# A change to a kernel

A Trainium2 kernel in Tile for eight cores. Each change is traced through the code before it is run; then its result is given, and at the end why.

## The inputs

From the reference program:

~~~python
D_MODEL = 1024
BATCH = 1
SEQ = 256
DEPTH = 2
N_MIXERS = 2
N_A_LAYERS = (DEPTH + 1) // 2
N_B_LAYERS = DEPTH // 2
N_VRES = max(N_B_LAYERS - 1, 0)
D_FF = 2816
CHUNK = 128
D_SGU = 2 * D_MODEL
SGU_GROUPS = 16
SGU_GROUP_DIM = D_SGU // SGU_GROUPS
RWKV_HEAD = 64
RWKV_HEADS = D_MODEL // RWKV_HEAD
DECAY_LORA = 64
AAA_LORA = 64
MV_LORA = 32
GATE_LORA = 160
GN_EPS = 64e-5
LN_EPS = 1e-5
DN_ALPHA = (2 * DEPTH) ** 0.25
DN_BETA = (8 * DEPTH) ** -0.25
kernel_name = "hybrid_sgu_rwkv7_macaron_deepnorm"
_first_inputs = setup_float32
_narrow_inputs = setup_float32
~~~

The reference program's inputs, by name, type and shape, before any split over the cores:

~~~text
x: bfloat16 [1, 256, 1024]
ln_g: bfloat16 [2, 3, 1024]
ln_b: bfloat16 [2, 3, 1024]
ffn_w_in: bfloat16 [2, 2, 1024, 5632]
ffn_w_out: bfloat16 [2, 2, 2816, 1024]
sgu_w_in: bfloat16 [1, 1024, 4096]
sgu_b_in: bfloat16 [1, 4096]
sgu_ln_g: bfloat16 [1, 2048]
sgu_ln_b: bfloat16 [1, 2048]
sgu_w_sp: bfloat16 [1, 16, 128, 128]
sgu_b_sp: bfloat16 [1, 16, 128]
sgu_w_out: bfloat16 [1, 2048, 1024]
rwkv_mu: bfloat16 [1, 6, 1024]
rwkv_w_rkv: bfloat16 [1, 3, 1024, 1024]
rwkv_w0: bfloat16 [1, 1024]
rwkv_w1: bfloat16 [1, 1024, 64]
rwkv_w2: bfloat16 [1, 64, 1024]
rwkv_a0: bfloat16 [1, 1024]
rwkv_a1: bfloat16 [1, 1024, 64]
rwkv_a2: bfloat16 [1, 64, 1024]
rwkv_v0: bfloat16 [0, 1024]
rwkv_v1: bfloat16 [0, 1024, 32]
rwkv_v2: bfloat16 [0, 32, 1024]
rwkv_g1: bfloat16 [1, 1024, 160]
rwkv_g2: bfloat16 [1, 160, 1024]
rwkv_k_k: bfloat16 [1, 1024]
rwkv_k_a: bfloat16 [1, 1024]
rwkv_r_k: bfloat16 [1, 16, 64]
rwkv_gn_g: bfloat16 [1, 1024]
rwkv_gn_b: bfloat16 [1, 1024]
rwkv_w_o: bfloat16 [1, 1024, 1024]
~~~

## The kernel

This version passes the check below. Parts that the changes do not touch are left out, as marked.

~~~python
import numpy as np
import ml_dtypes
from concourse import mybir
import concourse.bass as bass
BF = mybir.dt.bfloat16
F32 = mybir.dt.float32
I32 = mybir.dt.int32
ACT = mybir.ActivationFunctionType
OP = mybir.AluOpType
AX = mybir.AxisListType
ALPHA = 4.0 ** 0.25
LN_EPS = 1e-5
GN_EPS = 64e-5
EXPMH = float(np.exp(-0.5))
CORES = ("core_a", "core_b", "hbm")
GROUPS = [list(range(8))]
RSQRT_C = float(np.roots([1.0, -4.2, 7.0, -7.0])[np.argmin(np.abs(np.roots([1.0, -4.2, 7.0, -7.0]).imag))].real)
RSQRT_A = RSQRT_C - 4.2
RSQRT_B = 7.0 / RSQRT_C
RSQRT_GUESS = 1597463007.0 - 2.0 ** 23 * float(np.log2(3.2) / 7.0) - 2.0 ** 31
def input_shard_spec():
    return {
# ... lines 23 to 55 left out
C_EYE, C_HEYE, C_MEAN, C_HEAD, C_IU, C_SU, C_R, C_ONES, C_NEYE = 0, 1, 2, 3, 4, 5, 6, 9, 10
def kernel(tc, ins, outs):
    nc = tc.nc
    out = outs[0] if len(outs[0].shape) == 2 else outs[0][0]
    sb = tc.sbuf_pool(name="persist", bufs=1)
    wk = tc.sbuf_pool(name="work", bufs=2)
    ps = tc.psum_pool(name="psum", bufs=1)
    with sb as P, wk as W, ps as PS:
        _build(tc, nc, ins, out, P, W, PS)
class _Task:
    def __init__(self, gen, t, rank=0):
        self.gen, self.t, self.rank, self.end, self.on, self.eng = gen, t, rank, None, None, None
class _Merge:
    def __init__(self, keep_warm):
        self.live, self.free, self.now, self.keep_warm, self.running = [], {"PE": 1.3}, 0.0, keep_warm, None
        self.room, self.spare, self.scarce = {"mm": 7}, {"mm": list(range(7))}, {}
    def spawn(self, gen, t=None, rank=None):
        task = _Task(gen, self.now if t is None else t, self.running.rank if rank is None else rank)
        self.live.append(task)
        return task
    def rel(self, what, bank=0):
        self.room[what] += 1
        self.spare[what].append(bank)
    def _key(self, task):
        return max(task.t, self.free.get(task.eng, 0.0)), task.rank, task.t
# ... lines 81 to 115 left out
    def _kept(self, task):
        return 1 if task.rank >= 1 and any(k.rank < 1 for k in self.live) else 0
    def _blocked(self, task):
        on = task.on
        if on is None:
            return False
        if isinstance(on, str):
            return self.room[on] <= self._kept(task)
        if on.end is None:
            return True
        task.t, task.on = max(task.t, on.end), None
        return False
def _build(tc, nc, ins, out, P, W, PS):
    V, A, G, T, S = nc.vector, nc.scalar, nc.gpsimd, nc.tensor, nc.sync
    cst = _constants()
    NM = cst.shape[1]
    cdram = nc.inline_tensor(cst.reshape(128, NM * 128), name="consts")
    x_in = ins["x"][0]
    xin = [W.tile([128, 1024], BF, name="xin", tag="xc") for h in range(2)]
    C = P.tile([128, NM, 128], BF, name="C")
    S.dma_start(out=C[:, 0], in_=cdram[:, 0:128])
    A.dma_start(out=xin[0][:], in_=x_in[0:128, :])
    A.dma_start(out=xin[1][:], in_=x_in[128:256, :])
    zeros = P.tile([128, 128], BF, name="zeros")
    G.memset(zeros[:], 0.0)
    mhalf = P.tile([128, 2], F32, name="mhalf")
# ... lines 142 to 144 left out
    w_in = [P.tile([128, 8, 704], BF, name=f"w_in{f}") for f in range(4)]
    w_out = [P.tile([128, 3, 1024], BF, name=f"w_out{f}") for f in range(4)]
    def load_ffn_in(f, n):
        i, j = f // 2, f % 2
        src = ins["ffn_w_in"][i, j].rearrange("(p c) e -> p c e", p=128)
        for cc in range(0, 8, n):
            for g in range(2):
                S.dma_start(out=w_in[f][:, cc:cc + n, g * 352:(g + 1) * 352],
                            in_=src[:, cc:cc + n, bass.ds(pid * 352 + g * 2816, 352)])
    def load_ffn_out(f, eng):
        so = ins["ffn_w_out"][f // 2, f % 2]
        for k, m in ((0, 128), (1, 128), (2, 96)):
            for q in range(2):
                cols = slice(q * 512, (q + 1) * 512)
                eng.dma_start(out=w_out[f][0:m, k, cols], in_=so[k * 128:k * 128 + m, cols])
    load_ffn_in(0, 2)
    load_ffn_out(0, S)
    S.dma_start(out=C[:, 1:3].rearrange("p a b -> p (a b)"), in_=cdram[:, 128:3 * 128])
    lng = P.tile([128, 6, 8], BF, name="lng")
    lnb = P.tile([128, 6, 8], BF, name="lnb")
    for i in range(2):
        S.dma_start(out=lng[:, 3 * i:3 * i + 3], in_=ins["ln_g"][i].rearrange("j (p c) -> p j c", p=128))
        S.dma_start(out=lnb[:, 3 * i:3 * i + 3], in_=ins["ln_b"][i].rearrange("j (p c) -> p j c", p=128))
    su_w = P.tile([128, 8, 512], BF, name="su_w")
    su_o = P.tile([128, 2, 1024], BF, name="su_o")
    src = ins["sgu_w_in"][0].rearrange("(p c) e -> p c e", p=128)
    for g in (1, 0):
        for cc in range(0, 8, 2):
            S.dma_start(out=su_w[:, cc:cc + 2, g * 256:(g + 1) * 256],
                        in_=src[:, cc:cc + 2, bass.ds(pid * 256 + g * 2048, 256)])
    su_bu = P.tile([128, 2], BF, name="su_bu")
    su_bv = P.tile([1, 256], BF, name="su_bv")
    S.dma_start(out=su_bu[:], in_=ins["sgu_b_in"][0:1, bass.ds(pid * 256, 256)].rearrange("o (g p) -> p (o g)", p=128))
    S.dma_start(out=su_bv[:], in_=ins["sgu_b_in"][0:1, bass.ds(pid * 256 + 2048, 256)])
    su_sp = P.tile([128, 2, 128], BF, name="su_sp")
    S.dma_start(out=su_sp[:], in_=ins["sgu_w_sp"][0].rearrange("g t s -> t g s"))
    S.dma_start(out=C[:, 3:5].rearrange("p a b -> p (a b)"), in_=cdram[:, 3 * 128:5 * 128])
    S.dma_start(out=C[:, C_ONES], in_=cdram[:, C_ONES * 128:(C_ONES + 1) * 128])
    su_bsp = P.tile([1, 2, 128], BF, name="su_bsp")
    S.dma_start(out=su_bsp[:], in_=ins["sgu_b_sp"][:])
    su_g = P.tile([128, 2], BF, name="su_g")
    S.dma_start(out=su_g[:], in_=ins["sgu_ln_g"][:].rearrange("o (g p) -> p (o g)", p=128))
    su_lb = P.tile([128, 2, 128], BF, name="su_lb")
    S.dma_start(out=su_lb[:].rearrange("p a b -> p (a b)"), in_=ins["sgu_ln_b"][0].partition_broadcast(128))
# ... lines 189 to 196 left out
    S.dma_start(out=C[:, 5:C_ONES].rearrange("p a b -> p (a b)"), in_=cdram[:, 5 * 128:C_ONES * 128])
    S.dma_start(out=C[:, C_NEYE], in_=cdram[:, C_NEYE * 128:(C_NEYE + 1) * 128])
    rk_w = P.tile([128, 3, 8, 128], BF, name="rk_w")
# ... lines 200 to 203 left out
    l1 = P.tile([128, 8, 288], BF, name="l1")
    src = ins["rwkv_w1"][0].rearrange("(p c) e -> p c e", p=128)
    for q in range(2):
        S.dma_start(out=l1[:, 4 * q:4 * q + 4, 0:64], in_=src[:, 4 * q:4 * q + 4])
    src = ins["rwkv_a1"][0].rearrange("(p c) e -> p c e", p=128)
    for q in range(2):
        S.dma_start(out=l1[:, 4 * q:4 * q + 4, 64:128], in_=src[:, 4 * q:4 * q + 4])
    src = ins["rwkv_g1"][0].rearrange("(p c) e -> p c e", p=128)
    for q in range(2):
        S.dma_start(out=l1[:, 4 * q:4 * q + 4, 128:288], in_=src[:, 4 * q:4 * q + 4])
    mu = P.tile([128, 6, 8], BF, name="mu")
    for j in range(6):
        S.dma_start(out=mu[:, j], in_=ins["rwkv_mu"][0, j].rearrange("(p c) -> p c", p=128))
    l2 = P.tile([128, 3, 128], BF, name="l2")
    S.dma_start(out=l2[0:64, 0], in_=ins["rwkv_w2"][0])
    S.dma_start(out=l2[64:128, 0], in_=ins["rwkv_a2"][0])
    S.dma_start(out=l2[:, 1], in_=ins["rwkv_g2"][0, 0:128])
    S.dma_start(out=l2[0:32, 2], in_=ins["rwkv_g2"][0, 128:160])
    rv = P.tile([128, 8], BF, name="rv")
    for n, nm in enumerate(["rwkv_w0", "rwkv_a0", "rwkv_k_k", "rwkv_k_a", "rwkv_gn_g", "rwkv_gn_b"]):
        S.dma_start(out=rv[:, n:n + 1], in_=ins[nm][:].rearrange("o (p q) -> p (o q)", p=128))
    S.dma_start(out=rv[:, 6:7], in_=ins["rwkv_r_k"][0].rearrange("h (n q) -> (h n) q", q=1))
    wo = P.tile([128, 1024], BF, name="wo")
    for q in range(2):
        S.dma_start(out=wo[:, q * 512:(q + 1) * 512], in_=ins["rwkv_w_o"][0, :, q * 512:(q + 1) * 512])
    load_ffn_in(3, 1)
    load_ffn_out(3, S)
    NB = 6
    recv = [[P.tile([128, 8, 128], BF, name=f"recv{b}{h}") for h in range(2)] for b in range(2)] * 3
    xg = [[P.tile([128, 8, 8, 16], BF, name=f"xg{b}{h}") for h in range(2)] for b in range(2)] * 3
    stin = [P.tile([128, 2], F32, name=f"stin{h}") for h in range(2)]
    stout = [P.tile([128, 8, 2], F32, name=f"stout{h}") for h in range(2)]
    fin = [P.tile([16, 1024], BF, name=f"fin{h}") for h in range(2)]
    fout = [P.tile([128, 1024], BF, name=f"fout{h}") for h in range(2)]
    xs = [[P.tile([128, 8, 16], BF, name=f"xs{b}{h}") for h in range(2)] for b in range(NB - 1)]
    shared = [t[:] for r in recv[:2] for t in r] + [t[:] for r in xg[:2] for t in r] + [t[:] for t in stout] + [t[:] for t in fout]
    lngf = P.tile([128, 6, 8], F32, name="lngf")
    lnbf = P.tile([128, 6, 8], F32, name="lnbf")
    banks = [PS.tile([128, 512], F32, name=f"mm{i}", tag=f"mm{i}", bufs=1) for i in range(7)]
    owner = {}
    def mmt(shape=(128, 512), dt=F32):
        bank = M.spare["mm"].pop(0)
        flat = banks[bank][0:shape[0]]
        if dt == BF:
            flat = flat.bitcast(BF)
        n = int(np.prod(shape[1:]))
        view = flat[:, 0:n]
        if len(shape) == 3:
            view = view.rearrange("p (a b) -> p a b", b=shape[2])
        elif len(shape) == 4:
            view = view.rearrange("p (a b c) -> p a b c", b=shape[2], c=shape[3])
        owner[id(view)] = (bank, view)
        return view
    def rel(view):
        M.rel("mm", owner.pop(id(view))[0])
    aeye = P.tile([128, 128], F32, name="aeye")
    xres = [P.tile([128, 8, 16], F32, name=f"xres{h}") for h in range(2)]
    xT0 = W.tile([128, 8, 256], BF, name="xT0", tag="xT0", bufs=1)
    def xap(b, h, c):
        return xg[b - 1][h][:, :, c]
    dummy = PS.tile([128, 512], F32, name="dummy", tag="dummy", bufs=1)
    def keep_warm(n):
        for _ in range(n):
            T.matmul(dummy[:, 0:128], zeros[:], zeros[:], start=True, stop=True)
    M = _Merge(keep_warm)
    eb = C[:, C_EYE].unsqueeze(1).to_broadcast([128, 2, 128])
    def x_transpose(h):
        pt = []
# ... lines 272 to 278 left out
        xh = xT0[:, :, h * 128:(h + 1) * 128]
        yield M.now + 0.1
        V.tensor_copy(xh[:, 0:4], pt[0])
        rel(pt[0])
        A.copy(xh[:, 4:8], pt[1])
        rel(pt[1])
        hold("ACT", 0.5)
        yield "DVE", 0.35, 0.1
        def residual():
            V.tensor_copy(xres[h][:], xh[:, :, bass.ds(dpid * 16, 16)])
            yield "DVE", 0.2, 0.1
        M.spawn(residual(), rank=h + 0.5)
    def hold(eng, busy):
        M.free[eng] = max(M.free.get(eng, 0.0), M.now) + busy
    def rsqrt(v, shape, tag, fill=()):
        fill = list(fill)
        s = 3.2 ** (1.0 / 7.0)
        y, t, p = (W.tile(shape, F32, name=tag + n, tag=tag + n, bufs=1) for n in "ytp")
        V.tensor_scalar(out=y[:].bitcast(I32), in0=v[:].bitcast(I32), scalar1=-0.5, scalar2=RSQRT_GUESS, op0=OP.mult, op1=OP.add)
        yield "DVE", 0.08, 0.13
        V.tensor_tensor(t[:], y[:], y[:], op=OP.mult)
        if fill:
            fill.pop(0)()
        yield "DVE", 0.08, 0.13
        V.tensor_tensor(t[:], t[:], v[:], op=OP.mult)
        if fill:
            fill.pop(0)()
        yield "DVE", 0.08, 0.13
        V.scalar_tensor_tensor(p[:], t[:], RSQRT_A / s ** 2, t[:], op0=OP.add, op1=OP.mult)
        V.scalar_tensor_tensor(y[:], t[:], -RSQRT_C / s ** 2, y[:], op0=OP.add, op1=OP.mult)
        yield "DVE", 0.16, 0.13
        V.scalar_tensor_tensor(y[:], p[:], RSQRT_B / s ** 4, y[:], op0=OP.add, op1=OP.mult)
        yield "DVE", 0.08, 0.13
        return y
    def pool_rsqrt(v, n, tag):
        y = W.tile([128, n], F32, name=tag, tag=tag, bufs=1)
        G.tensor_tensor(y[:], v[:], mhalf[:, 0:n], op=OP.pow)
        yield "Pool", 0.35 + 0.16 * n, 0.15
        return y
    cc_box = []
    def send(dst, srcap, **kw):
        cc, sems = cc_box
        s = sems.pop()
        inc = cc.remote_dma_broadcast_einops(dst, srcap, remote_sem=s, **kw)
        cc.wait_inc(s, inc, acquire=[dst])
    def reduce_scatter(b, h, po):
        me, M.running.rank = M.running.rank, -2 + h
        part = W.tile([128, 8, 8, 16], BF, name="part", tag=f"part{h}", bufs=1)
        pv = part[:].rearrange("p s c t -> p c s t")
        V.tensor_copy(pv[:, 0:4], po[0].rearrange("p c (s t) -> p c s t", s=8))
        rel(po[0])
        A.copy(pv[:, 4:8], po[1].rearrange("p c (s t) -> p c s t", s=8))
        rel(po[1])
        hold("ACT", 0.5)
        yield "DVE", 0.6, 0.1
        send(recv[b][h][:], part[:].rearrange("p s c t -> p s (c t)"), rearrange="R p S f -> S p R f")
        yield "Pool", 0.05, 0.0
        arrives = M.now + (1.85 if M.now > 45 else 2.4)
        yield "acq", "mm"
        pl = mmt()
        T.matmul(pl[:, 0:128], aeye[:], xres[h][:].rearrange("p c t -> p (c t)"), start=True, stop=False)
        yield "PE", 0.27, 0.0
        yield arrives
        M.running.rank = me
        return pl
    def ln_gather(b, h, scaled, pl):
        me, M.running.rank = M.running.rank, -2 + h
        py = pl[:, 0:128]
        py3 = py.rearrange("p (c t) -> p c t", t=16)
        pst = pl[:, 128:160].rearrange("p (s t) -> p s t", t=16)
        for r in range(8):
            T.matmul(py, C[:, C_HEYE if scaled else C_EYE], recv[b][h][:, r], start=False, stop=r == 7)
        yield "PE", 0.53, 0.2
        yy = W.tile([128, 2, 8, 16], BF, name="yy", tag=f"yy{h}", bufs=1)
        A.activation(yy[:, 1], py3, ACT.Square)
        yield "ACT", 0.16, 0.0
        A.copy(yy[:, 0], py3)
        yield "ACT", 0.16, 0.15
        for c in range(8):
            T.matmul(pst, C[:, C_MEAN], yy[:, :, c], start=c == 0, stop=c == 7)
        yield "PE", 0.22, 0.2
        m2 = W.tile([128, 16], F32, name="m2", tag=f"m2{h}", bufs=1)
        mean = W.tile([128, 16], F32, name="mean", tag=f"mean{h}", bufs=1)
        v = W.tile([128, 16], F32, name="v", tag=f"v{h}", bufs=1)
        y = W.tile([128, 8, 16], F32, name="y", tag=f"y{h}", bufs=1)
        V.tensor_copy(mean[:], pst[:, 0])
        yield "DVE", 0.09, 0.13
        V.tensor_tensor(m2[:], mean[:], mean[:], op=OP.mult)
        yield "DVE", 0.08, 0.13
        V.scalar_tensor_tensor(v[:], pst[:, 1], LN_EPS, m2[:], op0=OP.add, op1=OP.subtract)
        yield "DVE", 0.09, 0.13
        bc = lambda ap: ap.unsqueeze(1).to_broadcast([128, 8, 16])
        gb = lambda ap: ap.unsqueeze(2).to_broadcast([128, 8, 16])
        def centre():
            V.tensor_tensor(y[:], py3, bc(mean[:]), op=OP.subtract)
            rel(pl)
            hold("DVE", 0.2)
        def gain():
            V.tensor_tensor(y[:], y[:], gb(lngf[:, b]), op=OP.mult)
            hold("DVE", 0.2)
        r = yield from rsqrt(v, [128, 16], f"lr{h}", [centre, gain])
        V.tensor_tensor(y[:], y[:], bc(r[:]), op=OP.mult)
        yield "DVE", 0.2, 0.13
        if b < NB - 1:
            V.tensor_tensor(xs[b][h][:], y[:], gb(lnbf[:, b]), op=OP.add)
            yield "DVE", 0.2, 0.1
            send(xg[b][h][:].rearrange("p r c t -> p r (c t)"), xs[b][h][:].rearrange("p c t -> p (c t)"),
                 repeat="R p f -> S p R f")
            def residual():
                V.tensor_tensor(xres[h][:], y[:], gb(lnbf[:, b]), op=OP.add)
                yield "DVE", 0.2, 0.13
            M.spawn(residual(), rank=h + 0.5)
            yield "Pool", 0.05, 1.85 if M.now > 45 else 2.4
            M.running.rank = me
        else:
            yb = W.tile([128, 8, 16], BF, name="yb", tag=f"yb{h}", bufs=1)
            V.tensor_tensor(yb[:], y[:], gb(lnbf[:, b]), op=OP.add)
            yield "DVE", 0.2, 0.1
            pf = []
            for q in range(2):
                yield "acq", "mm"
                pf.append(mmt((16, 4, 128), BF))
                for c in range(4):
                    T.transpose(pf[q][:, c], yb[:, 4 * q + c], C[:, C_EYE])
                yield "PE", 0.25, 0.0
            yield M.now + 0.1
            fv = fin[h][:].rearrange("t (p c) -> t c p", c=8)
            V.tensor_copy(fv[:, 0:4], pf[0])
            rel(pf[0])
            A.copy(fv[:, 4:8], pf[1])
            rel(pf[1])
            yield "DVE", 0.6, 0.1
            send(fout[h][:], fin[h][:], repeat="R t f -> S (R t) f")
            yield "Pool", 0.05, 1.85
            S.dma_start(out=out[h * 128:(h + 1) * 128, :], in_=fout[h][:])
    def out_proj(wtiles, acts, tasks=None):
        if tasks:
            yield tasks[0]
        po = []
        for i in range(2):
            yield "acq", "mm"
            po.append(mmt((128, 4, 128)))
        n = len(acts)
        for k in range(n):
            if tasks:
                yield tasks[k]
            wv = wtiles[k].rearrange("f (p c) -> f c p", c=8)
            for c in range(8):
                T.matmul(po[c // 4][:, c % 4], wv[:, c], acts[k], start=k == 0 and c % 4 == 0, stop=k == n - 1,
                         skip_group_check=True)
                if c % 4 == 3:
                    yield "PE", 0.26, 0.0
        yield "PE", 0.0, 0.2
        return po
    FT = [(0, 128), (128, 128), (256, 96)]
    def ln_params():
        A.mul(aeye[:], C[:, C_EYE], ALPHA)
        V.tensor_copy(lngf[:], lng[:])
        V.tensor_copy(lnbf[:], lnb[:])
        yield "DVE", 0.2, 0.1
    def ffn_first():
        yield 4.4
        M.spawn(ln_params(), 12.5, 4)
        ts = [M.spawn(x_transpose(h), 4.4 + 0.8 * h, h) for h in range(2)]
        def one(h):
            yield ts[h]
            yield "acq", "mm"
            pa = mmt((128, 2, 2, 128))
            yield "acq", "mm"
            pb = mmt((128, 1, 2, 128))
            pg = [pa[:, 0], pa[:, 1], pb[:, 0]]
            for c in range(8):
                yield 6.2 + 1.09 * (c // 2)
                for k, (o, m) in enumerate(FT):
                    for g in range(2):
                        T.matmul(pg[k][0:m, g], w_in[0][:, c, g * 352 + o:g * 352 + o + m],
                                 xT0[:, c, h * 128:(h + 1) * 128],
                                 start=c == 0 and g == 0 and k != 1, stop=c == 7, skip_group_check=True)
                yield "PE", 0.4, 0.0
            yield M.now + 0.2
            M.spawn(half(h, (pg, (None, pa, pb))), rank=h)
        M.spawn(one(0), rank=0)
        yield ts[0]
        M.spawn(one(1), M.now + 0.3, 1)
    def ffn(b, h, f, ready=None):
        hT = W.tile([128, 3, 128], BF, name="hT", tag=f"hT{h}", bufs=1)
        def act(k, m, pg, whole):
            th = W.tile([128, 128], F32, name="th", tag=f"th{h}", bufs=3)
            A.activation(th[0:m], pg[0:m, 0], ACT.Silu)
            yield "ACT", 0.16, 0.15
            V.tensor_tensor(hT[0:m, k], th[0:m], pg[0:m, 1], op=OP.mult)
            if whole is not None:
                rel(whole)
            yield "DVE", 0.2, 0.1
        tasks = []
        if ready:
            tasks = [M.spawn(act(k, m, ready[0][k], ready[1][k])) for k, (o, m) in enumerate(FT)]
        for k, (o, m) in enumerate([] if ready else FT):
            yield "acq", "mm"
            pg = mmt((128, 2, 128))
            for g in range(2):
                for c in range(8):
                    T.matmul(pg[0:m, g], w_in[f][:, c, g * 352 + o:g * 352 + o + m], xap(b, h, c),
                             start=c == 0, stop=c == 7)
                    if c % 4 == 3:
                        yield "PE", 0.26, 0.0
            tasks.append(M.spawn(act(k, m, pg, pg), M.now + 0.2))
        po = yield from out_proj([w_out[f][0:m, k] for k, (o, m) in enumerate(FT)],
                                 [hT[0:m, k] for k, (o, m) in enumerate(FT)], tasks)
        pl = yield from reduce_scatter(b, h, po)
        yield from ln_gather(b, h, True, pl)
    def contiguous(b, h):
        xc = W.tile([128, 8, 129], BF, name="xc", tag=f"xc{h}", bufs=1)
        src = xg[b - 1][h][:].rearrange("p r c t -> p c r t")
        for cp, lo in ((V.tensor_copy, 0), (A.copy, 4)):
            cp(xc[:, lo:lo + 4, 1:129].rearrange("p c (r t) -> p c r t", t=16), src[:, lo:lo + 4])
        return xc
    sug = P.tile([128, 2], F32, name="sug")
    subu = P.tile([128, 2], F32, name="subu")
    suWT = P.tile([128, 2, 128], BF, name="suWT")
    suc = P.tile([128, 2, 128], F32, name="suc")
    ones = C[0:1, C_ONES]
    def sgu_prep():
        V.tensor_scalar(out=sug[:], in0=su_g[:], scalar1=float(np.sqrt(8.0)), scalar2=None, op0=OP.mult)
        V.tensor_copy(subu[:], su_bu[:])
        yield "acq", "mm"
        pt = mmt((128, 2, 128), BF)
        for g in range(2):
            T.transpose(pt[:, g], su_sp[:, g], C[:, C_EYE])
        yield "PE", 0.2, 0.2
        V.tensor_tensor(suWT[:], pt[:], C[:, C_IU].unsqueeze(1).to_broadcast([128, 2, 128]), op=OP.mult)
        rel(pt)
        yield "DVE", 0.33, 0.1
        yield "acq", "mm"
        pc = mmt((128, 2, 128))
        for g in range(2):
            T.matmul(pc[:, g], su_lb[:, g], suWT[:, g], start=True, stop=False)
            T.matmul(pc[:, g], ones, su_bsp[:, g], start=False, stop=True)
        yield "PE", 0.3, 0.2
        V.tensor_copy(suc[:], pc[:])
        rel(pc)
        yield "DVE", 0.33, 0.1
    def sgu(b, h):
        xc = contiguous(b, h)
        yield "DVE", 0.5, 0.1
        yield "acq", "mm"
        pv = mmt((128, 256))
        for c in range(8):
            T.matmul(pv[:], xc[:, c, 1:129], su_w[:, c, 256:512], start=c == 0, stop=False)
            if c % 4 == 3:
                yield "PE", 0.45, 0.0
        T.matmul(pv[:], ones, su_bv[:], start=False, stop=True)
        yield "PE", 0.1, 0.2
        v = W.tile([128, 256], F32, name="sv", tag=f"sv{h}", bufs=1)
        uT = W.tile([128, 2, 128], F32, name="uT", tag=f"uT{h}", bufs=1)
        def stats():
            A.activation(v[:], pv[:], ACT.Gelu)
            rel(pv)
            yield "ACT", 1.5, 0.15
            bs = W.tile([128, 6], F32, name="bs", tag=f"bs{h}", bufs=1)
            V.bn_stats(bs[:], v[:])
            yield "DVE", 0.33, 0.13
            mv = W.tile([128, 2], F32, name="mv", tag=f"mv{h}", bufs=1)
            V.bn_aggr(mv[:], bs[:])
            yield "DVE", 0.1, 0.13
            V.tensor_copy(stin[h][:, 0:1], mv[:, 0:1])
            V.scalar_tensor_tensor(stin[h][:, 1:2], mv[:, 0:1], mv[:, 0:1], mv[:, 1:2], op0=OP.mult, op1=OP.add)
            yield "DVE", 0.2, 0.1
            send(stout[h][:], stin[h][:], repeat="R p f -> S p R f")
            yield "Pool", 0.05, 1.3
            ss = W.tile([128, 2], F32, name="ss", tag=f"ss{h}", bufs=1)
            V.tensor_reduce(ss[:], stout[h][:].rearrange("p r f -> p f r"), axis=AX.X, op=OP.add)
            yield "DVE", 0.1, 0.13
            m2 = W.tile([128, 1], F32, name="sm2", tag=f"sm2{h}", bufs=1)
            vv = W.tile([128, 1], F32, name="svv", tag=f"svv{h}", bufs=1)
            V.scalar_tensor_tensor(m2[:], ss[:, 0:1], 0.125, ss[:, 0:1], op0=OP.mult, op1=OP.mult)
            yield "DVE", 0.08, 0.13
            V.scalar_tensor_tensor(vv[:], ss[:, 1:2], 8.0 * LN_EPS, m2[:], op0=OP.add, op1=OP.subtract)
            V.tensor_scalar(out=ss[:, 0:1], in0=ss[:, 0:1], scalar1=0.125, scalar2=None, op0=OP.mult)
            yield "DVE", 0.15, 0.13
            r = yield from pool_rsqrt(vv, 1, f"sr{h}")
            V.tensor_scalar(out=vn[:].rearrange("p a b -> p (a b)"), in0=v[:], scalar1=ss[:, 0:1], scalar2=r[:, 0:1],
                            op0=OP.subtract, op1=OP.mult)
            yield "DVE", 0.3, 0.1
        vn = W.tile([128, 2, 128], BF, name="vn", tag=f"vn{h}", bufs=1)
        st = M.spawn(stats(), M.now + 0.2)
        for g in range(2):
            yield "acq", "mm"
            pu = mmt((128, 128))
            for c in range(8):
                T.matmul(pu[:], su_w[:, c, g * 128:(g + 1) * 128], xap(b, h, c), start=c == 0, stop=c == 7)
                if c % 4 == 3:
                    yield "PE", 0.26, 0.0
            yield "PE", 0.0, 0.2
            A.activation(uT[:, g], pu[:], ACT.Gelu, bias=subu[:, g:g + 1])
            rel(pu)
            yield "ACT", 0.16, 0.0
        yield st
        um = W.tile([128, 2, 128], BF, name="um", tag=f"um{h}", bufs=1)
        tm = W.tile([128, 2, 128], F32, name="tm", tag=f"tm{h}", bufs=1)
        def mix(g):
            yield "acq", "mm"
            pm = mmt((128, 128))
            T.matmul(pm[:], vn[:, g], suWT[:, g], start=True, stop=True)
            yield "PE", 0.06, 0.2
            V.scalar_tensor_tensor(tm[:, g], pm[:], sug[:, g:g + 1], suc[:, g], op0=OP.mult, op1=OP.add)
            rel(pm)
            yield "DVE", 0.2, 0.13
            V.tensor_tensor(um[:, g], tm[:, g], uT[:, g], op=OP.mult)
            yield "DVE", 0.2, 0.1
        tasks = [M.spawn(mix(g)) for g in range(2)]
        po = yield from out_proj([su_o[:, 0], su_o[:, 1]], [um[:, 0], um[:, 1]], tasks)
        pl = yield from reduce_scatter(b, h, po)
        yield from ln_gather(b, h, False, pl)
    rvf = P.tile([128, 16], F32, name="rvf")
    muf = P.tile([128, 6, 8], F32, name="muf")
    rkA = rk_w
    rkB = P.tile([128, 3, 8, 128], BF, name="rkB")
    lA = l1
    lB = P.tile([128, 8, 288], BF, name="lB")
    def rwkv_prep():
        V.tensor_copy(rvf[:, 0:7], rv[:, 0:7])
        V.tensor_copy(muf[:], mu[:])
        yield "DVE", 0.2, 0.13
        V.tensor_scalar(out=rvf[:, 8:12], in0=rvf[:, 0:4], scalar1=0.5, scalar2=None, op0=OP.mult)
        yield "DVE", 0.1, 0.5
        mcol = lambda j, c: muf[:, j, c:c + 1]
        for j, (lo, hi) in ((3, (0, 64)), (4, (64, 128)), (5, (128, 288))):
            for c in range(8):
                A.mul(lB[:, c, lo:hi], l1[:, c, lo:hi], mcol(j, c))
                yield "ACT", 0.2, 0.02
        for q in range(4):
            V.tensor_tensor(lA[:, 2 * q:2 * q + 2], l1[:, 2 * q:2 * q + 2], lB[:, 2 * q:2 * q + 2], op=OP.subtract)
            yield "DVE", 0.4, 0.1
        for n in (1, 0, 2):
            for c in range(8):
                A.mul(rkB[:, n, c], rk_w[:, n, c], mcol(n, c))
                yield "ACT", 0.2, 0.02
            for q in range(2):
                V.tensor_tensor(rkA[:, n, 4 * q:4 * q + 4], rk_w[:, n, 4 * q:4 * q + 4], rkB[:, n, 4 * q:4 * q + 4], op=OP.subtract)
                yield "DVE", 0.4, 0.1
    S0 = P.tile([128, 64], F32, name="S0")
    spare = {}
    state_done = _Task(None, 0.0)
    def rwkv(b, h):
        def wt(nm, shape=(128, 128), dt=F32):
            if len(shape) == 3 and shape[2] == 128 and dt == BF:
                n = shape[1] * 128
                if (h, nm) not in spare:
                    for w in (w_in, w_out):
                        at = spare.get((h, id(w)), 0)
                        if at + n <= w[h].shape[1] * w[h].shape[2]:
# ... lines 631 to 634 left out
                flat = w[h][:].rearrange("p c e -> p (c e)")
                return flat[:, at:at + n].rearrange("p (a b) -> p a b", b=128)
            return W.tile(list(shape), dt, name=nm, tag=f"{nm}{h}", bufs=1)
        sl = [slice(0, 64), slice(64, 128)]
        xcs = []
        if h == 0:
            warm = W.tile([128, 1], F32, name="warm", tag="warm", bufs=1)
            A.activation(warm[:], rvf[:, 0:1], ACT.Exp)
            hold("ACT", 1.4)
        def previous():
            xcs.append(contiguous(b, h))
            hold("ACT", 0.52)
            yield "DVE", 0.4, 0.0
            if h == 0:
                V.memset(xcs[0][:, :, 0:1], 0.0)
            else:
                V.tensor_copy(xcs[0][:, :, 0:1], xg[b - 1][0][:, 7, :, 15:16])
            yield "DVE", 0.08, 0.1
        t_xc = M.spawn(previous())
        aqP, rP = (wt(n, (128, 2, 128), BF) for n in ("aqP", "rP"))
        for t in (aqP, rP):
            G.memset(t[64:128, 0], 0.0)
            G.memset(t[0:64, 1], 0.0)
        def proj(dst, wA, wB):
            for c in range(8):
                T.matmul(dst, wA(c), xap(b, h, c), start=c == 0, stop=False)
                if c % 4 == 3:
                    yield "PE", 0.26, 0.0
            yield t_xc
            xc = xcs[0]
            for c in range(8):
                T.matmul(dst, wB(c), xc[:, c, 0:128], start=False, stop=c == 7)
                if c % 4 == 3:
                    yield "PE", 0.26, 0.0
        yield "acq", "mm"
        pl = mmt((128, 128))
        yield from proj(pl[:], lambda c: lA[:, c, 0:128], lambda c: lB[:, c, 0:128])
        lw, tw, ta = wt("lw", dt=BF), wt("tw"), wt("ta")
        LL, EE, En, cm = wt("LL", (128, 129)), wt("EE", (128, 129)), wt("En"), wt("cm", (128, 2))
# ... lines 674 to 676 left out
        def decay():
            A.activation(lw[0:64], pl[0:64], ACT.Tanh)
            yield "ACT", 0.16, 0.0
            A.copy(lw[64:128], pl[64:128])
            rel(pl)
            hold("ACT", 0.16)
            yield M.now + 0.1
            yield "acq", "mm"
            pw = mmt((128, 128))
# ... lines 686 to 689 left out
            yield "PE", 0.12, 0.2
            A.activation(tw[:], pw[:], ACT.Tanh, bias=rvf[:, 8:9], scale=0.5)
            rel(pw)
            yield "ACT", 0.26, 0.0
            A.activation(ta[:], pa[:], ACT.Tanh, bias=rvf[:, 9:10], scale=0.5)
            rel(pa)
            hold("ACT", 0.26)
            yield M.now + 0.12
            V.tensor_tensor_scan(L, C[:, C_ONES], tw[:], 0.0, op0=OP.add, op1=OP.add)
# ... lines 699 to 741 left out
        def keys2():
            V.tensor_scalar(out=kf[:], in0=ta[:], scalar1=-1.0, scalar2=rvf[:, 11:12], op0=OP.add, op1=OP.mult)
            yield "DVE", 0.2, 0.13
            V.scalar_tensor_tensor(kf[:], kf[:], 1.0, ks[:], op0=OP.add, op1=OP.mult)
            yield "DVE", 0.2, 0.13
            V.tensor_tensor(kT[:], kf[:], En[:], op=OP.mult)
            yield "DVE", 0.2, 0.1
# ... lines 749 to 751 left out
        pr = mmt((128, 128))
# ... lines 753 to 755 left out
        def recept():
            A.copy(rs[:], pr[:])
            rel(pr)
            yield "ACT", 0.16, 0.1
            yield t_key
            for hd in range(2):
                V.tensor_tensor(rP[sl[hd], hd], rs[sl[hd]], Ep[sl[hd]], op=OP.mult)
                yield "DVE", 0.2, 0.1
            V.scalar_tensor_tensor(rkr[:], rs[:], rvf[:, 6:7], kf[:], op0=OP.mult, op1=OP.mult)
            yield "DVE", 0.2, 0.1
# ... lines 766 to 768 left out
        pvv, xc = mmt((128, 128)), xcs[0]
# ... lines 770 to 822 left out
        def score(lhs, rhs, dst, m):
            yield "acq", "mm"
            pz = mmt((128, 2, 128))
            T.matmul(pz, lhs[:], rhs[:], start=True, stop=True)
            yield "PE", 0.13, 0.2
            V.tensor_tensor(dst[:], pz, C[:, m].unsqueeze(1).to_broadcast([128, 2, 128]), op=OP.mult)
            rel(pz)
            yield "DVE", 0.33, 0.1
        def mm2(l0, r0, l1, r1):
            pz = mmt((128, 2, 128))
            T.matmul(pz[:, 0], l0, r0, start=True, stop=True)
            T.matmul(pz[:, 1], l1, r1, start=True, stop=True)
            return pz
        def to_sbuf(dst, pz, n, act):
            if act:
                A.copy(dst, pz)
            else:
                V.tensor_copy(dst, pz)
            rel(pz)
            if act:
                yield "ACT", 0.04 + 0.12 * n, 0.1
            else:
                yield "DVE", 0.07 + 0.13 * n, 0.1
# ... lines 846 to 849 left out
        def inverse(hd):
# ... lines 851 to 880 left out
            XX = bt("XX", 2)
# ... lines 882 to 885 left out
            X, XT = XX[:, 0], XX[:, 1]
# ... lines 887 to 918 left out
            XT = factors[hd][0][1]
# ... lines 920 to 937 left out
        def rest():
            yield t_key
            yield from score(kT, aqP, AkT, C_SU)
            ak_done.end = M.now
            yield t_rec
            yield from score(bT, rP, RbT, C_IU)
            yield from score(kT, rP, RkT, C_IU)
        def start_state():
            yield state_done
            ec = wt("ec", (128, 1))
            A.activation(ec[:], LL[:, 64:65], ACT.Exp, scale=-hE)
            yield "ACT", 0.1, 0.1
            V.tensor_scalar(out=S0z[:], in0=S0[:], scalar1=ec[:], scalar2=None, op0=OP.mult)
            yield "DVE", 0.15, 0.1
        Us = [wt(f"U{hd}", (128, 64), BF) for hd in range(2)]
        def solve(hd):
# ... lines 954 to 957 left out
            yield "acq", "mm"
            pu = mmt((128, 64))
            T.matmul(pu[:], AkT[:, hd], vN[:, sl[hd]], start=True, stop=h == 0)
            if h == 1:
                T.matmul(pu[:], aqP[:, hd], S0z[:], start=False, stop=True)
            yield "PE", 0.08, 0.2
            src = wt(f"t0{hd}", (128, 64), BF)
            V.tensor_scalar(out=src[:], in0=pu[:], scalar1=qn[:, hd:hd + 1], scalar2=None, op0=OP.mult)
            rel(pu)
            yield "DVE", 0.14, 0.1
            for n, (done, lhs) in enumerate(factors[hd]):
                yield done
                dst = Us[hd] if n == 3 else wt(f"t{n + 1}{hd}", (128, 64), BF)
                yield "acq", "mm"
                pu = mmt((128, 64))
                T.matmul(pu, lhs, src[:], start=True, stop=n == 0)
                if n:
                    T.matmul(pu, eye, src[:], start=False, stop=True)
                yield "PE", 0.07, 0.2
                if hd:
                    A.copy(dst[:], pu)
                else:
                    V.tensor_copy(dst[:], pu)
                rel(pu)
                yield "ACT" if hd else "DVE", 0.14, 0.1
                src = dst
        yield key_done
        ak_done, S0z = event(), wt("S0z", (128, 64), BF)
        ts = [M.spawn(inverse(hd)) for hd in range(2)]
        t_rest = M.spawn(rest(), rank=h + 0.3)
        t_s0 = M.spawn(start_state(), rank=h + 0.3) if h else None
        t_gate = M.spawn(gate(), rank=h + 1.4)
        t_sol = [M.spawn(solve(hd), rank=h + 0.1) for hd in range(2)]
        for t in [t_rest, t_val]:
            yield t
        if h == 0:
            def state():
                yield "acq", "mm"
                pS = mmt((128, 64))
                for hd in range(2):
                    T.matmul(pS[sl[hd]], bkN[:, 0, sl[hd]], Us[hd][:], start=True, stop=False)
                    T.matmul(pS[sl[hd]], bkN[:, 1, sl[hd]], vN[:, sl[hd]], start=False, stop=True)
                yield "PE", 0.15, 0.2
                V.tensor_scalar(out=S0[:], in0=pS[:], scalar1=Ep[:, 127:128], scalar2=None, op0=OP.mult)
                rel(pS)
                yield "DVE", 0.15, 0.1
                state_done.end = M.now
            yield "acq", "mm"
            pbn = mmt((128, 2, 128), BF)
            T.transpose(pbn[:, 0], bT[:], C[:, C_EYE])
            T.transpose(pbn[:, 1], kT[:], C[:, C_EYE])
            bkN = wt("bkN", (128, 2, 128), BF)
            A.copy(bkN[:], pbn[:])
            rel(pbn)
            hold("ACT", 0.3)
            yield "PE", 0.13, 0.0
        for t in t_sol:
            yield t
        if h == 0:
            M.spawn(state(), M.now + 0.1)
        yield "acq", "mm"
        py = mmt((128, 2, 64))
        for hd in range(2):
            T.matmul(py[:, hd], RbT[:, hd], Us[hd][:], start=True, stop=False)
            if h == 1:
                T.matmul(py[:, hd], rP[:, hd], S0z[:], start=False, stop=False)
            T.matmul(py[:, hd], RkT[:, hd], vN[:, sl[hd]], start=False, stop=True)
        yield "PE", 0.2, 0.2
        Y = py
# ... lines 1027 to 1032 left out
        yield "DVE", 0.2, 0.13
        V.tensor_scalar(out=gv[:], in0=mv[:, :, 1], scalar1=GN_EPS, scalar2=None, op0=OP.add)
        yield "DVE", 0.08, 0.13
        r = yield from pool_rsqrt(gv, 2, f"gr{h}")
        yn = wt("yn", dt=BF)
        for hd in range(2):
            V.tensor_scalar(out=yn[:, sl[hd]], in0=Y[:, hd], scalar1=mv[:, hd, 0:1], scalar2=r[:, hd:hd + 1],
                            op0=OP.subtract, op1=OP.mult)
        rel(py)
        yield "DVE", 0.25, 0.1
# ... lines 1043 to 1047 left out
        o1, oT = wt("o1"), wt("oT", dt=BF)
        V.scalar_tensor_tensor(o1[:], pyt[:], rvf[:, 4:5], base[:], op0=OP.mult, op1=OP.add)
        rel(pyt)
        yield "DVE", 0.2, 0.13
        V.tensor_tensor(oT[:], o1[:], gT[:], op=OP.mult)
        yield "DVE", 0.2, 0.1
        po = yield from out_proj([wo[:]], [oT[:]])
        pl = yield from reduce_scatter(b, h, po)
        yield from ln_gather(b, h, False, pl)
    prep = []
    def half(h, ready):
        yield from ffn(0, h, 0, ready)
        yield prep[0]
        yield from sgu(1, h)
        yield from ffn(2, h, 1)
        yield from ffn(3, h, 2)
        yield prep[1]
        yield from rwkv(4, h)
        yield from ffn(5, h, 3)
    E = mybir.EngineType
    with tc.collective(replica_groups=GROUPS, shared_outs=shared, sems=2 * (2 * NB + 1)) as cc:
        cc_box.extend([cc, list(cc.sems)])
        with tc.manual_schedule(engines={E.PE, E.Activation, E.DVE, E.Pool}):
            prep.extend([M.spawn(sgu_prep(), 21.0, 4), M.spawn(rwkv_prep(), 58.0, 4)])
            M.spawn(ffn_first(), 0.0, 0)
            M.run()
~~~

## The check

Each version is built for the chip and then run in the instruction-level simulator with its race detector on. The run must end, and the outputs must be finite and agree with the reference within bounds. A version can fail by a data race, a semaphore race, a deadlock, NaN or inf, wrong values, a read of memory that it has not written, or a refusal by the build. The simulator fills memory that was never written with NaN and refuses most reads of bytes that still belong to an earlier tile. Tile gives a tile its slot at its first write; tiles of one tag take their slots in the order in which the code first writes them, while other ready work may be reordered; a deadlock over slots is found when the kernel is built.

## Change 1, to the kernel above

~~~diff
--- before.py
+++ after.py
@@ -236,7 +236,10 @@
     fin = [P.tile([16, 1024], BF, name=f"fin{h}") for h in range(2)]
     fout = [P.tile([128, 1024], BF, name=f"fout{h}") for h in range(2)]
     xs = [[P.tile([128, 8, 16], BF, name=f"xs{b}{h}") for h in range(2)] for b in range(NB - 1)]
-    shared = [t[:] for r in recv[:2] for t in r] + [t[:] for r in xg[:2] for t in r] + [t[:] for t in stout] + [t[:] for t in fout]
+    FOLD = (0, 1, 2, 4)
+    rg = [[P.tile([128, 8, 16], F32, name=f"rg{b}{h}") for h in range(2)] for b in range(2)] * 3
+    rg_sent = {(b, h): _Task(None, 0.0) for b in FOLD for h in range(2)}
+    shared = [t[:] for r in rg[:2] for t in r] + [t[:] for r in recv[:2] for t in r] + [t[:] for r in xg[:2] for t in r] + [t[:] for t in stout] + [t[:] for t in fout]
     lngf = P.tile([128, 6, 8], F32, name="lngf")
     lnbf = P.tile([128, 6, 8], F32, name="lnbf")
     banks = [PS.tile([128, 512], F32, name=f"mm{i}", tag=f"mm{i}", bufs=1) for i in range(7)]
@@ -341,15 +344,90 @@
         yield arrives
         M.running.rank = me
         return pl
+    def ln_fold(b, h, pl, py3, pst, yy, bc, gb):
+        m2, mean, v = (W.tile([128, 16], F32, name=n, tag=f"{n}{h}", bufs=1) for n in ("m2", "mean", "v"))
+        y = W.tile([128, 8, 16], F32, name="y", tag=f"y{h}", bufs=1)
+        got_mean, centred = _Task(None, 0.0), _Task(None, 0.0)
+        def deviation():
+            yield M.now + 0.3
+            yield "acq", "mm"
+            pe = mmt((128, 16))
+            for c in range(8):
+                T.matmul(pe, C[:, C_MEAN], yy[:, 1, c], start=c == 0, stop=c == 7)
+            yield "PE", 0.15, 0.2
+            yield got_mean
+            V.tensor_tensor(m2[:], mean[:], mean[:], op=OP.mult)
+            yield "DVE", 0.08, 0.13
+            V.scalar_tensor_tensor(v[:], pe, LN_EPS, m2[:], op0=OP.add, op1=OP.subtract)
+            rel(pe)
+            yield "DVE", 0.08, 0.13
+            r = yield from rsqrt(v, [128, 16], f"lr{h}")
+            send(rg[b][h][:], r[:], repeat="R p t -> S p R t")
+            yield "Pool", 0.05, 0.0
+            rg_sent[b, h].end = M.now + 1.6
+            yield centred
+            M.running.rank = h + 0.5
+            V.tensor_tensor(y[:], y[:], gb(lngf[:, b]), op=OP.mult)
+            yield "DVE", 0.2, 0.13
+            V.tensor_tensor(y[:], y[:], bc(r[:]), op=OP.mult)
+            yield "DVE", 0.2, 0.13
+            V.tensor_tensor(xres[h][:], y[:], gb(lnbf[:, b]), op=OP.add)
+            yield "DVE", 0.2, 0.13
+        A.copy(yy[:, 0], py3)
+        yield "ACT", 0.16, 0.0
+        A.activation(yy[:, 1], py3, ACT.Square)
+        hold("ACT", 0.16)
+        M.spawn(deviation(), rank=M.running.rank + 0.1)
+        yield M.now + 0.15
+        for c in range(8):
+            T.matmul(pst[:, 0], C[:, C_MEAN], yy[:, 0, c], start=c == 0, stop=c == 7)
+        yield "PE", 0.15, 0.2
+        V.tensor_copy(mean[:], pst[:, 0])
+        yield "DVE", 0.09, 0.13
+        got_mean.end = M.now
+        V.tensor_tensor(y[:], py3, bc(mean[:]), op=OP.subtract)
+        rel(pl)
+        yield "DVE", 0.2, 0.13
+        V.tensor_tensor(xs[b][h][:], y[:], gb(lngf[:, b]), op=OP.mult)
+        yield "DVE", 0.2, 0.1
+        centred.end = M.now
+        send(xg[b][h][:].rearrange("p r c t -> p r (c t)"), xs[b][h][:].rearrange("p c t -> p (c t)"),
+             repeat="R p f -> S p R f")
+        if h == 0 and b:
+            M.spawn(offset({1: 1, 2: 2, 4: 3}[b], b), rank=0.4)
+        yield "Pool", 0.05, 1.85 if M.now > 45 else 2.4
+    fb = [P.tile([128, 3, 2], F32, name=f"fb{f}") for f in range(4)]
+    fb_done = [[_Task(None, 0.0) for k in range(3)] for f in range(4)]
+    def offset(f, b):
+        for k, (o, m) in enumerate(FT):
+            yield "acq", "mm"
+            pf = mmt((128, 2))
+            for g in range(2):
+                for c in range(8):
+                    T.matmul(pf[0:m, g:g + 1], w_in[f][:, c, g * 352 + o:g * 352 + o + m], lnb[:, b, c:c + 1],
+                             start=c == 0, stop=c == 7)
+                yield "PE", 0.53, 0.0
+            yield M.now + 0.2
+            V.tensor_copy(fb[f][0:m, k], pf[0:m])
+            rel(pf)
+            yield "DVE", 0.08, 0.1
+            fb_done[f][k].end = M.now
     def ln_gather(b, h, scaled, pl):
         me, M.running.rank = M.running.rank, -2 + h
+        fold = b in FOLD
         py = pl[:, 0:128]
         py3 = py.rearrange("p (c t) -> p c t", t=16)
         pst = pl[:, 128:160].rearrange("p (s t) -> p s t", t=16)
         for r in range(8):
             T.matmul(py, C[:, C_HEYE if scaled else C_EYE], recv[b][h][:, r], start=False, stop=r == 7)
         yield "PE", 0.53, 0.2
+        bc = lambda ap: ap.unsqueeze(1).to_broadcast([128, 8, 16])
+        gb = lambda ap: ap.unsqueeze(2).to_broadcast([128, 8, 16])
         yy = W.tile([128, 2, 8, 16], BF, name="yy", tag=f"yy{h}", bufs=1)
+        if fold:
+            yield from ln_fold(b, h, pl, py3, pst, yy, bc, gb)
+            M.running.rank = me
+            return
         A.activation(yy[:, 1], py3, ACT.Square)
         yield "ACT", 0.16, 0.0
         A.copy(yy[:, 0], py3)
@@ -367,8 +445,6 @@
         yield "DVE", 0.08, 0.13
         V.scalar_tensor_tensor(v[:], pst[:, 1], LN_EPS, m2[:], op0=OP.add, op1=OP.subtract)
         yield "DVE", 0.09, 0.13
-        bc = lambda ap: ap.unsqueeze(1).to_broadcast([128, 8, 16])
-        gb = lambda ap: ap.unsqueeze(2).to_broadcast([128, 8, 16])
         def centre():
             V.tensor_tensor(y[:], py3, bc(mean[:]), op=OP.subtract)
             rel(pl)
@@ -464,6 +540,18 @@
         hT = W.tile([128, 3, 128], BF, name="hT", tag=f"hT{h}", bufs=1)
         def act(k, m, pg, whole):
             th = W.tile([128, 128], F32, name="th", tag=f"th{h}", bufs=3)
+            if not ready:
+                gu = W.tile([128, 2, 128], F32, name="gu", tag=f"gu{h}", bufs=3)
+                yield rg_sent[b - 1, h]
+                V.tensor_tensor(gu[0:m], pg[0:m], rall(b, h)[0:m].unsqueeze(1).to_broadcast([m, 2, 128]), op=OP.mult)
+                rel(pg)
+                yield "DVE", 0.33, 0.13
+                yield fb_done[f][k]
+                A.activation(th[0:m], gu[0:m, 0], ACT.Silu, bias=fb[f][0:m, k, 0:1])
+                yield "ACT", 0.16, 0.15
+                V.scalar_tensor_tensor(hT[0:m, k], gu[0:m, 1], fb[f][0:m, k, 1:2], th[0:m], op0=OP.add, op1=OP.mult)
+                yield "DVE", 0.2, 0.1
+                return
             A.activation(th[0:m], pg[0:m, 0], ACT.Silu)
             yield "ACT", 0.16, 0.15
             V.tensor_tensor(hT[0:m, k], th[0:m], pg[0:m, 1], op=OP.mult)
@@ -487,6 +575,8 @@
                                  [hT[0:m, k] for k, (o, m) in enumerate(FT)], tasks)
         pl = yield from reduce_scatter(b, h, po)
         yield from ln_gather(b, h, True, pl)
+    def rall(b, h):
+        return rg[b - 1][h][:].rearrange("p r t -> p (r t)")
     def contiguous(b, h):
         xc = W.tile([128, 8, 129], BF, name="xc", tag=f"xc{h}", bufs=1)
         src = xg[b - 1][h][:].rearrange("p r c t -> p c r t")
@@ -495,12 +585,35 @@
         return xc
     sug = P.tile([128, 2], F32, name="sug")
     subu = P.tile([128, 2], F32, name="subu")
+    subv = P.tile([128, 256], F32, name="subv")
+    boff = P.tile([128, 8, 128], BF, name="boff")
+    one = P.tile([1, 1], F32, name="one")
     suWT = P.tile([128, 2, 128], BF, name="suWT")
     suc = P.tile([128, 2, 128], F32, name="suc")
     ones = C[0:1, C_ONES]
     def sgu_prep():
         V.tensor_scalar(out=sug[:], in0=su_g[:], scalar1=float(np.sqrt(8.0)), scalar2=None, op0=OP.mult)
-        V.tensor_copy(subu[:], su_bu[:])
+        V.memset(one[:], 1.0)
+        V.tensor_copy(boff[:], lnb[:, 0].unsqueeze(2).to_broadcast([128, 8, 128]))
+        yield "DVE", 1.2, 0.1
+        yield "acq", "mm"
+        pc = mmt((128, 256))
+        for c in range(8):
+            T.matmul(pc, boff[:, c], su_w[:, c, 256:512], start=c == 0, stop=False)
+        T.matmul(pc, ones, su_bv[:], start=False, stop=True)
+        yield "PE", 1.2, 0.2
+        V.tensor_copy(subv[:], pc)
+        rel(pc)
+        yield "DVE", 0.33, 0.1
+        yield "acq", "mm"
+        pc = mmt((128, 2))
+        for g in range(2):
+            for c in range(8):
+                T.matmul(pc[:, g:g + 1], su_w[:, c, g * 128:(g + 1) * 128], lnb[:, 0, c:c + 1], start=c == 0, stop=c == 7)
+        yield "PE", 1.1, 0.2
+        V.tensor_tensor(subu[:], pc, su_bu[:], op=OP.add)
+        rel(pc)
+        yield "DVE", 0.1, 0.1
         yield "acq", "mm"
         pt = mmt((128, 2, 128), BF)
         for g in range(2):
@@ -524,17 +637,27 @@
         yield "acq", "mm"
         pv = mmt((128, 256))
         for c in range(8):
-            T.matmul(pv[:], xc[:, c, 1:129], su_w[:, c, 256:512], start=c == 0, stop=False)
+            T.matmul(pv[:], xc[:, c, 1:129], su_w[:, c, 256:512], start=c == 0, stop=c == 7)
             if c % 4 == 3:
-                yield "PE", 0.45, 0.0
-        T.matmul(pv[:], ones, su_bv[:], start=False, stop=True)
-        yield "PE", 0.1, 0.2
+                yield "PE", 0.53, 0.0
+        yield M.now + 0.2
         v = W.tile([128, 256], F32, name="sv", tag=f"sv{h}", bufs=1)
         uT = W.tile([128, 2, 128], F32, name="uT", tag=f"uT{h}", bufs=1)
         def stats():
-            A.activation(v[:], pv[:], ACT.Gelu)
+            yield rg_sent[b - 1, h]
+            yield "acq", "mm"
+            pr = mmt((128, 1))
+            T.matmul(pr, rall(b, h)[0:1], one[:], start=True, stop=True)
+            yield "PE", 0.2, 0.2
+            rn = W.tile([128, 1], F32, name="rn", tag=f"rn{h}", bufs=1)
+            V.tensor_copy(rn[:], pr)
+            rel(pr)
+            yield "DVE", 0.08, 0.13
+            V.scalar_tensor_tensor(v[:], pv[:], rn[:, 0:1], subv[:], op0=OP.mult, op1=OP.add)
             rel(pv)
-            yield "ACT", 1.5, 0.15
+            yield "DVE", 0.33, 0.13
+            A.activation(v[:], v[:], ACT.Gelu)
+            yield "ACT", 0.27, 0.15
             bs = W.tile([128, 6], F32, name="bs", tag=f"bs{h}", bufs=1)
             V.bn_stats(bs[:], v[:])
             yield "DVE", 0.33, 0.13
@@ -570,8 +693,11 @@
                 if c % 4 == 3:
                     yield "PE", 0.26, 0.0
             yield "PE", 0.0, 0.2
-            A.activation(uT[:, g], pu[:], ACT.Gelu, bias=subu[:, g:g + 1])
+            yield rg_sent[b - 1, h]
+            V.tensor_tensor(uT[:, g], pu[:], rall(b, h), op=OP.mult)
             rel(pu)
+            yield "DVE", 0.2, 0.13
+            A.activation(uT[:, g], uT[:, g], ACT.Gelu, bias=subu[:, g:g + 1])
             yield "ACT", 0.16, 0.0
         yield st
         um = W.tile([128, 2, 128], BF, name="um", tag=f"um{h}", bufs=1)
@@ -1065,7 +1191,7 @@
         yield from rwkv(4, h)
         yield from ffn(5, h, 3)
     E = mybir.EngineType
-    with tc.collective(replica_groups=GROUPS, shared_outs=shared, sems=2 * (2 * NB + 1)) as cc:
+    with tc.collective(replica_groups=GROUPS, shared_outs=shared, sems=2 * (2 * NB + 1) + 2 * len(FOLD)) as cc:
         cc_box.extend([cc, list(cc.sems)])
         with tc.manual_schedule(engines={E.PE, E.Activation, E.DVE, E.Pool}):
             prep.extend([M.spawn(sgu_prep(), 21.0, 4), M.spawn(rwkv_prep(), 58.0, 4)])
~~~

### Trace

1. Hunks in diff order.
 - Setup: `FOLD`, `rg` (four F32 [128,8,16] tiles, listed three times), `rg_sent`; `rg` joins `shared`.
 - `ln_fold`, with tasks `deviation` and `offset`: tags m2, mean, v, y and lr, one extra PSUM bank each, sends to `rg` and `xg`, tiles `fb`.
 - `ln_gather`: `bc`/`gb` move up; b in 0, 1, 2, 4 branches to `ln_fold`.
 - `ffn.act`: new tag `gu{h}` (bufs=3), reads of `rg` and `fb`.
 - `rall`; `subv`, `boff`, `one`; a longer `sgu_prep`.
 - `sgu`: bias matmul removed from `pv`, scaling added in `stats` and for `uT`.
 - `sems` grows by `2 * len(FOLD)`.

2. Semaphores. Per half, the old code sends 6 reduce-scatters, 5 gathers, 1 statistics exchange and 1 final send: 13, so 26 in all, which equals 2*(2*6+1). The new `send(rg...)` runs for 4 values of b and 2 halves, 8 more. The constant becomes 34, so `sems.pop()` gives each send its own semaphore and never empties.

3. Algebra. `xs = (x - mean) * g` now travels without the reciprocal deviation. The true input is r_t·xg + b. `act` forms `gu = pg * r`, then Silu(gu0 + fb0) and (gu1 + fb1)·th. `offset` computes W^T·lnb[:, b], with map {1:1, 2:2, 4:3}: ffn(2) uses f=1 after norm 1, ffn(3) uses f=2 after norm 2, ffn(5) uses f=3 after norm 4. Norm 0 feeds `sgu`, where `subu` and `subv` add W^T·lnb[:, 0] to the biases. Norm 3 feeds rwkv and is not in `FOLD`; norm 5 is the output. No consumer of a folded `xg` lacks its scale.

4. Token order. `repeat="R p t -> S p R t"` puts rank R's 16 values at `rg[:, R]`; `rall` flattens to R*16+t. `xap` is `xg[...][:, :, c]`, also (r, t). In `sgu`, `contiguous` uses (r t) as well. The per-token column comes from matmul with lhsT `rall[0:1]` [1,128] and rhs `one` [1,1], both F32, output [128,1]. It reads row 0 alone, while the ffn reads all rows. `C_MEAN` must therefore put the mean on every partition; its data lie in the omitted `_constants`, but the old code used the same `mean` tile against every partition.

5. Does `rg[0]` get overwritten by b=2 while `sgu(1, h)` reads it? The readers are the `uT` multiplies and the `pr` matmul. Both lead to `um`, then `out_proj`, then reduce-scatter 1. A peer's b=2 send needs reduce-scatter 2 from every core, which follows. For b=4 the last readers are ffn(3)'s three `gu` multiplies, ahead of reduce-scatter 3. `rg[1]` takes b=1 only. The overwrite follows the reads through data.

6. The source `r` is a work tile of tag `lr{h}y`, bufs=1, rewritten at the next norm. That norm waits for all peers' next reduce-scatter, and each peer's contribution uses the `rg` it received (b=2: ffn(3); b=4: ffn(5)). So the broadcast has been consumed before the rewrite.

7. Trace order of new names. `got_mean.end` is set after the write of `mean`; `deviation` yields on it before `m2`. `centred.end` is set after `xs` reads y; only then does `deviation` scale y in place. `rg_sent` is set after the send and its `wait_inc(... acquire=[dst])`, and every `rall` reader yields on it. `fb_done[f][k].end` follows the copy of that `fb`. k=2 writes 96 rows and reads 96.

8. `xres` has no event. Could reduce-scatter b+1 be traced before `deviation` adds lnb? After `rg_sent` the consumers resume 1.6 later, while the three DVE steps are ready at once, about 1 µs of model time; `_key` sorts by time first. The consumer then still runs an activation, `out_proj`, a `part` copy and a send before the `aeye` matmul. The body of `run` is omitted, but the printed key places the update well ahead.

9. Banks. Can waiting tasks hold all 7? An ffn half holds at most 3 `pg` while waiting on `rg_sent`; two halves hold 6. Deviations rank -1.9 and -0.9, so `_kept` reserves nothing from them and the seventh bank serves. `pe` waits only on `mean`, which needs no bank. `sgu` holds `pv` and one `pu` per half, 4 in all, leaving room for `pr`. `pg` is released before `fb_done` is awaited, so `offset` is not starved. No cycle over banks appears.

10. Pool order. Each send is followed by its wait; all cores run the same order, and send k depends only on work traced earlier. An `xg` wait ahead of an `rg` send delays it but cannot close a loop.

11. PSUM groups. `pst[:, 0]` starts in the bank holding finished `py`; the Trainium skill's PSUM page says `first_mm` clears bits, not data, so `py3` stays readable for the subtract. `pf` and `pc` finish column 0's eight matmuls before column 1 starts, safe likewise. `pv` now closes with `stop=c == 7`, its bias moved into `subv`.

12. Operands. Each new DVE instruction has one PSUM input at most (`pg`, `pv`, `pu`, `pc` or `pe`) beside SBUF ones, and GpSimd touches none of them in PSUM. New matmuls pair BF16 with BF16 or F32 with F32. `rel` receives the same view object that `mmt` returned in each new place.

13. Slots. `gu{h}` has 3 buffers for 3 acts; the next ffn's acts come after `out_proj` awaited all three. `th` likewise. `y`, `mean`, `v`, `m2` are last touched by `deviation`, before the next norm by step 8.

14. Space. Growth per partition: `rg` 2048, `boff` 2048, `subv` 1024, `gu` 6144, others small: about 11.3 KB. Printed persistent tiles come to roughly 142 KB, printed work tiles outside rwkv to about 33 KB. The rwkv tiles are partly left out, so the total cannot be formed; usable space is about 208 KiB, and printed lines show no overflow.

15. Weighing. No certain fault was found. The riskiest access is the remote write into `rg[0]` at b=2 over `sgu`'s reads, closed by reduce-scatter 1 preceding it on every core through `um`. What remains is SBUF space and the unseen `run`. The forecast is that the version passes.

Verdict before the run: it passes the check (chance of passing: 80 in 100).

### Result

The version passed the check.

## Why change 1 passed

A near version deadlocked:

~~~text
concourse.bass_interp.DeadlockException: Deadlock detected!
Tile gu_2755 (needed by I-2756, InstTensorTensor from kernel.py::546) is waiting for a slot of tag 'gu0' of pool 'work' (bufs=2); all of that tag's slots are held by gu_2688, gu_2730.
If the tiles on a line above must be live at the same time, raise bufs= for their tag or give some of them another tag.
Core 0, ins I-2760, InstTensorScalarPtr from kernel.py::313 deadlocked waiting for instruction I-2756, InstTensorTensor from kernel.py::546 to start in instruction I-2760
[cut]
~~~

From that version to this one:

~~~diff
--- before.py
+++ after.py
@@ -542,5 +542,5 @@
             th = W.tile([128, 128], F32, name="th", tag=f"th{h}", bufs=3)
             if not ready:
-                gu = W.tile([128, 2, 128], F32, name="gu", tag=f"gu{h}", bufs=2)
+                gu = W.tile([128, 2, 128], F32, name="gu", tag=f"gu{h}", bufs=3)
                 yield rg_sent[b - 1, h]
                 V.tensor_tensor(gu[0:m], pg[0:m], rall(b, h)[0:m].unsqueeze(1).to_broadcast([m, 2, 128]), op=OP.mult)
~~~

The weakest place is the tag `gu{h}`. Each `act` of a later ffn fills a `gu` on the Vector queue, yields `fb_done[f][k]`, runs the Silu on ScalarE, and only then reads the tile a last time with the Vector `scalar_tensor_tensor` into `hT`. `FT` has three entries, so three such tasks may fill their tiles before the first does its last read.

With `bufs=2` the near version stopped: I-2756, the third fill, waited for a slot of `gu0`, held by gu_2688 and gu_2730. I-2760, an InstTensorScalarPtr, waited for I-2756 to start. The message is cut and does not name the reads that would free a slot; likely they are `scalar_tensor_tensor` instructions queued behind I-2756 on the in-order Vector queue.

`bufs=3` gives each of the three fills its own slot. The next ffn of that half cannot bring a fourth early: `out_proj` yields `tasks[0]`, then `tasks[k]` for every k, so all three last reads are issued first, and the tag carries h. The deciding rule, from the message, is that tiles live at the same time must each have a slot. The near version gave no program; the passing one is shown by the simulator only.

On a chip. No chip run of this version is shown, and a pass in the simulator leaves that open.

The trace in hindsight. Step 13 decided it: "3 buffers for 3 acts", with `out_proj` awaiting all three. It did not say why two would fail.

Step 10 is false: "An `xg` wait ahead of an `rg` send delays it". By default `cc.wait_inc` executes nothing and holds no engine; this core's later accesses of the `acquire=` buffer wait.

Step 12's list "(`pg`, `pv`, `pu`, `pc` or `pe`)" is incomplete: `pr`, `pf`, `pst` and `py3` are also PSUM inputs. One per instruction still holds.

Step 8 rested on the left-out `run`; step 4 left `C_MEAN` to the left-out `_constants`; step 14 could not total the space. The pass settles these for this build.

To carry over. When a change adds a work tile that is filled and last read, with a wait between, on one engine whose order `tc.manual_schedule` fixes as written, count how many tasks can fill it before the first last read, and check that `bufs` covers that count and that later tasks are held back until those reads are issued.
